# A change to a kernel

A Trainium2 kernel in raw Bass. Each change is traced through the code before it is run; then its result is given, and at the end why.

## The inputs

From the reference program:

~~~python
D_MODEL = 1024
BATCH = 1
SEQ = 256
DEPTH = 2
D_MIX = D_MODEL
RG_WIDTH = D_MIX // 2
RG_BLOCKS = 8
RG_BLOCK = RG_WIDTH // RG_BLOCKS
CONV_W = 4
RG_C = 8.0
A_MIN = 0.9
A_MAX = 0.999
NSA_WIDTH = D_MIX - RG_WIDTH
HEAD_DIM = 64
N_HEADS = NSA_WIDTH // HEAD_DIM
N_KV = 2
HPG = N_HEADS // N_KV
KV_WIDTH = N_KV * HEAD_DIM
ROPE_DIM = HEAD_DIM // 4
ROPE_THETA = 500000.0
CMP_LEN = 32
CMP_STRIDE = 16
CMP_HIDDEN = 2 * HEAD_DIM
SEL_LEN = 64
SEL_TOPN = 16
WINDOW = 512
N_BRANCH = 3
Q_BLOCK = 128
EPS = 1e-6
NEG = -1e30
BIG = 1e30
N_IN = 2 * RG_WIDTH + 2 * NSA_WIDTH + 6 * KV_WIDTH + N_BRANCH * N_HEADS
DEPTH_2 = 1
HEAD = 64
RW_HEADS = 8
RW_DIM = RW_HEADS * HEAD
FOX_HEADS = 8
FOX_DIM = FOX_HEADS * HEAD
MIX_DIM = RW_DIM + FOX_DIM
DECAY_LORA = 64
AAA_LORA = 64
GATE_LORA = 128
RW_SPLITS = (RW_DIM, DECAY_LORA, RW_DIM, RW_DIM, AAA_LORA, GATE_LORA)
RW_COLS = sum(RW_SPLITS)
FOX_SPLITS = (FOX_DIM, FOX_DIM, FOX_DIM, FOX_HEADS)
FOX_COLS = sum(FOX_SPLITS)
N_GROUPS = 8
def setup_inputs(seed=0):
    out = dict(first_inputs(seed))
    for name, value in second_inputs(seed + 1).items():
        if name != "x":
            out[name + "_2"] = value
    return out
def setup_inputs(seed=0):
    import zlib
    import numpy as np
    out = dict(_drawn_inputs(seed))
    spreads = {}
    factors = {'norm_g': 2.908,
     'rg_br': 8.0,
     'rg_bi': 8.0,
     'q_norm_g': 6.112,
     'k_norm_g': 7.866,
     'cmp_pe_k': 8.0,
     'cmp_pe_v': 4.095,
     'rw_w2_2': 64.0,
     'rw_a0_2': 22.24,
     'rw_k_k_2': 200.0,
     'rw_ln_b_2': 172.104,
     'fox_q_norm_w_2': 19.888,
     'fox_k_norm_w_2': 51.471,
     'router_group_b_2': 64.0,
     'router_expert_b_2': 38.632,
     'norm_mix_w_2': 2.886,
     'rw_a2_2': 3.139,
     'rw_k_a_2': 8.0,
     'rw_r_k_2': 4.238,
     'rw_ln_w_2': 59.311,
     'norm_ffn_w_2': 8.0,
     'router_group_w_2': 2.784,
     'router_expert_w_2': 3.023,
     'exp_w_gate_2': 2.804,
     'fox_b_f_2': 3.748}
    for name, (base, spread) in spreads.items():
        noise = np.random.default_rng([zlib.crc32(name.encode()), seed]).standard_normal(out[name].shape)
        drawn = base * np.exp(spread * noise) if base else spread * noise
        out[name] = __import__('jax').numpy.asarray(drawn.astype(out[name].dtype))
    for name, factor in factors.items():
        out[name] = (out[name] * factor).astype(out[name].dtype)
    return out
~~~

## The kernel

This version passes the check below. Parts that the changes do not touch are left out, as marked.

~~~python
from contextlib import ExitStack
import numpy as np
import concourse.bass as bass
from concourse import mybir
F32 = mybir.dt.float32
I32 = mybir.dt.int32
U32 = mybir.dt.uint32
ALU = mybir.AluOpType
ACT = mybir.ActivationFunctionType
AX = mybir.AxisListType
P = 128
T = 256
MT = T // P
D = 1024
KC = D // P
# ... lines 16 to 23 left out
CONV_W = 4
# ... lines 25 to 35 left out
NE = 64
NGROUP, EPG = 8, 8
DE = 512
BLK = 32
# ... lines 40 to 95 left out
def shape(ap, *dims):
    return ap.to_broadcast(list(dims))
def semaphores(nc, ctx, names, suffix=""):
    sems = {n: ctx.enter_context(nc.semaphore(n + suffix)) for n in names}
    nums = sorted(s.num for s in sems.values())
    assert nums == list(range(nums[0], nums[0] + len(nums)))
    return sems, range(nums[0], nums[-1] + 1)
# ... lines 103 to 110 left out
def view(ap, *dims):
    names = "abcd"[:len(dims)]
    return ap.rearrange(f"p ({' '.join(names)}) -> p {' '.join(names)}", **dict(zip(names, dims)))
# ... lines 114 to 123 left out
def layers_part(nc, ctx, a, mem, psum, const):
    slot, loaded = mem["slots"], mem["loaded"]
    X, XN, HT = mem["x"], mem["xn"], mem["ht"]
    arrived, release = mem["arrived"], mem["release"]
    ident, B = const("ident"), psum
# ... lines 129 to 172 left out
    S, layer_sems = semaphores(nc, ctx, names)
# ... lines 174 to 192 left out
    with nc.Block() as block:
        @block.sync
        def _(sp):
# ... lines 196 to 264 left out
        def _(pool):
# ... lines 266 to 292 left out
        def _(act):
            def square(m, done):
                nc.scalar.activation(junk[:, m * D:(m + 1) * D], X[:, m * D:(m + 1) * D], ACT.Square,
                                     accum_out=ss[:, m:m + 1]).then_inc(done, 1)
# ... lines 297 to 299 left out
            def early(dst, src):
                act.dma_start(dst, src).then_inc(mem["rows2_in"], 16)
# ... lines 302 to 312 left out
            with act.Fori(0, DEPTH) as l:
                act.wait_ge(S["rows_transposed"], 1)
                nc.scalar.copy(params_both.rearrange("p l r -> p (l r)"), B[7][:, 0:P]).then_inc(S["both_ready"], 1)
                act.wait_ge(S["both_ready"], 1)
                nc.scalar.copy(params.unsqueeze(1), params_both[:, bass.ds(l, 1)]).then_inc(S["params_ready"], 1)
# ... lines 318 to 326 left out
                for m in range(MT):
                    v = B[7][:, m * 256:(m + 1) * 256].rearrange("p (k d) -> p k d", d=HD)
                    nc.scalar.copy(qk[:, m, 8:10], v[:, 0:2]).then_inc(S["qk_copied"], 1)
                    nc.scalar.copy(vsw[:, m, 0], v[:, 2:4]).then_inc(S["qk_copied"], 1)
                for m in range(MT):
                    act.wait_ge(S["kwvw_done"], m + 1)
                    v = B[m][:, 0:256].rearrange("p (k d) -> p k d", d=HD)
                    nc.scalar.copy(qk[:, m, 10:12], v[:, 0:2]).then_inc(S["qk_copied"], 1)
                    nc.scalar.copy(vsw[:, m, 1], v[:, 2:4]).then_inc(S["qk_copied"], 1)
# ... lines 336 to 342 left out
                for m in range(MT):
                    act.wait_ge(S["qk_transposed"], m + 1)
                    b0, b1 = (B[4], B[5]) if m == 0 else (B[7], B[0])
                    nc.scalar.copy(qt[:, m], b0[:, :].rearrange("p (j t) -> p j t", j=HPG)).then_inc(S["qkt_ready"], 1)
# ... lines 347 to 360 left out
                nc.scalar.copy(kct[:, 0:NB], B[1][:, 256:256 + NB]).then_inc(S["kct_ready"], 1)
# ... lines 362 to 385 left out
                def evacuate(n, groups=None):
                    for g in groups or range(GROUPS[n]):
# ... lines 388 to 391 left out
                        nc.scalar.copy(pt[:, k % NRING], B[k % 2][:, :].rearrange("p (b t) -> p b t", b=4)).then_inc(S["pt_ready"], 1)
                exps(0)
                for m in range(MT):
                    act.wait_ge(S["pc_transposed"], m + 1)
                    nc.scalar.copy(pct[:, m], B[m][:, 0:256].rearrange("p (g t) -> p g t", g=NG)).then_inc(S["pct_ready"], 1)
# ... lines 397 to 404 left out
                for m in range(MT):
                    act.wait_ge(S["yb_transposed"], m + 1)
                    nc.scalar.copy(ybt[:, :, m * P:(m + 1) * P], B[m][:, :].rearrange("p (k t) -> p k t", k=4)).then_inc(S["ybt_ready"], 1)
# ... lines 408 to 412 left out
        def _(pe):
            pe.wait_ge(mem["const_in"], 16)
            with pe.Fori(0, DEPTH) as l:
# ... lines 416 to 418 left out
                for m in range(MT):
                    pe.wait_ge(S["xn_ready"], m + 1)
                    xn = XN[:, m * D:(m + 1) * D].rearrange("p (k c) -> p k c", c=KC)
                    for c in range(KC):
                        t = nc.tensor.transpose(B[2 * m + c // 4][:, c % 4 * P:(c % 4 + 1) * P], xn[:, :, c], ident)
                        if c % 4 == 3:
                            t.then_inc(S["h_transposed"], 1)
                def tokens(m, out, w, cols):
# ... lines 427 to 434 left out
                for m in range(MT):
                    pe.wait_ge(S["ht_ready"], 2 * (m + 1))
                    tokens(m, B[4 + m][:, :], chunk(Q_S, 512), slice(0, 512)).then_inc(S["q_done"], 1)
                pe.wait_ge(mem["rows_in"], 16 * 7 * DEPTH)
                nc.tensor.transpose(B[7][:, 0:P], rows, ident).then_inc(S["rows_transposed"], 1)
# ... lines 440 to 444 left out
                for m in range(MT):
                    tokens(m, B[7][:, m * 256:(m + 1) * 256], kv, slice(256, 512)).then_inc(S["ksvs_done"], 1)
                pe.wait_ge(loaded[KW_S], first_of_two)
                pe.wait_ge(mem["br_loaded"], weights)
                for m in range(MT):
                    tokens(m, B[m][:, 0:NKW], chunk(KW_S, NKW), slice(0, NKW)).then_inc(S["kwvw_done"], 1)
# ... lines 451 to 497 left out
                for m in range(MT):
                    if m:
                        pe.wait_ge(S["sgr_ready"], 1)
                    tokens(m, B[2 * m][:, :], chunk(NSAG_S, 512), slice(0, 512)).then_inc(S["nsag_done"], 1)
# ... lines 502 to 589 left out
        def _(dve):
# ... lines 591 to 593 left out
            with dve.Fori(0, DEPTH) as l:
                after = Chain(dve, S["dve_step"])
                V = nc.vector
                for m in range(MT):
                    dve.wait_ge(mem["first_rstd"], m + 1)
                    V.tensor_scalar(XN[:, m * D:(m + 1) * D], X[:, m * D:(m + 1) * D], rstd[:, m:m + 1], None, ALU.mult)\
                        .then_inc(S["xn_ready"], 1)
                dve.wait_ge(mem["norm_in"], 16)
                for m in range(MT):
                    for b in range(2):
                        dve.wait_ge(S["h_transposed"], 2 * m + b + 1)
                        V.tensor_tensor(ht[:, 4 * b:4 * b + 4, m * P:(m + 1) * P], B[2 * m + b][:, :].rearrange("p (c t) -> p c t", c=4),
                                        shape(norm_g[:, bass.ds(l, 1), 4 * b:4 * b + 4].rearrange("p l c -> p c l"), P, 4, P), ALU.mult)\
                            .then_inc(S["ht_ready"], 1)
# ... lines 608 to 621 left out
                for v in range(2):
                    for g in range(NG):
                        src = B[6][64 * g:64 * g + 64, v * T:(v + 1) * T]
# ... lines 625 to 636 left out
                V.tensor_reduce(ssq, sqk, AX.X, ALU.add).then_inc(S["qk_ss"], 1)
# ... lines 638 to 662 left out
                V.tensor_reduce(ssk[0:NB], kan, AX.X, ALU.add).then_inc(S["kc_ss"], 1)
# ... lines 664 to 682 left out
                xt = xc[:, :, CONV_W - 1:]
                after(V.tensor_scalar(xt, tr, 1.0, None, ALU.add))
                after(V.reciprocal(xt, xt))
                V.tensor_tensor(tr, tr, xt, ALU.mult).then_inc(S["uq_in"], 1)
# ... lines 687 to 693 left out
                for m in range(MT):
# ... lines 695 to 700 left out
                    V.tensor_tensor(cs[:, m], cs[:, m], shape(cmax.unsqueeze(2), P, NH, NB), ALU.subtract).then_inc(S["cmp_shifted"], 1)
# ... lines 702 to 733 left out
                for m in range(MT):
# ... lines 735 to 737 left out
                    V.tensor_tensor(pc[:, m].rearrange("p g (j k) -> p (g j) k", k=32)[:, :, 0:NB], cs[:, m],
                                    shape(one.unsqueeze(1), P, NH, NB), ALU.mult).then_inc(S["pc_ready"], 1)
# ... lines 740 to 771 left out
                dve.sem_clear(layer_sems)
                dve.sem_clear(arrived)
# ... lines 774 to 808 left out
def mixer_part(nc, ctx, a, mem, psum, layout, first, second):
    slot, loaded = mem["slots"], mem["loaded"]
    X, XN, HT = mem["x"], mem["xn"], mem["ht"]
    B = psum
# ... lines 813 to 815 left out
    def const(name):
        at, w = layout[name]
        return const2[:, at - first:at - first + w] if at >= first else mem["const"][:, at:at + w]
    ident = const("ident")
# ... lines 820 to 860 left out
    both = dict(zip(("NT", "N", "NO", "F", "AKT", "P2", "P2T", "P4", "P4T", "P8", "Q"), places))
# ... lines 862 to 873 left out
    S, mixer_sems = semaphores(nc, ctx, names, "_2")
# ... lines 875 to 894 left out
    with nc.Block() as block:
        @block.sync
        def _(sp):
# ... lines 898 to 911 left out
        def _(pool):
            nc.gpsimd.memset(raw[:, :, 0:1], 0.0).then_inc(S["pool_step"], 1)
            steps = [1]
            def inv_root(out, src, scale, eps, ready, n, done):
                pool.wait_ge(ready, n)
                nc.gpsimd.tensor_scalar(out, src, scale, eps, ALU.mult, ALU.add).then_inc(S["pool_step"], 1)
                steps[0] += 1
                pool.wait_ge(S["pool_step"], steps[0])
                nc.gpsimd.tensor_tensor(out, out, const("minus_half")[0:out.shape[0], 0:out.shape[1]], ALU.pow).then_inc(done, 1)
# ... lines 921 to 928 left out
            G.tensor_tensor(rk, rk, shape(params[:, ROW_RK:ROW_RK + CT].unsqueeze(2), P, CT, T), ALU.mult).then_inc(S["rk_ready"], 1)
# ... lines 930 to 935 left out
            for m in range(MT):
                x = X[:, m * D:(m + 1) * D]
                pool.wait_ge(S["fox_taken"], 2 * (m + 1))
                G.tensor_tensor(x, x, XN[:, m * D:(m + 1) * D], ALU.add).then_inc(S["fox_added"], 1)
# ... lines 940 to 956 left out
        def _(act):
            n = [0]
            def small(dst, src):
                act.dma_start(dst, src).then_inc(S["small_in"], 16)
# ... lines 961 to 971 left out
            act.dma_start(gain3, shape(a["norm_ffn_w_2"], P, D)).then_inc(mem["router_in"], 16)
# ... lines 973 to 976 left out
            act.dma_start(b_route[:, NGROUP:], shape(a["router_expert_b_2"], P, NE)).then_inc(mem["router_in"], 16)
            assert n[0] == N_SMALL2
            act.wait_ge(S["params_transposed"], 1)
            nc.scalar.copy(params, B[7][:, 0:NROWS2]).then_inc(S["params_ready"], 1)
            act.wait_ge(S["params_ready"], 1)
            nc.scalar.mul(half_b.rearrange("p a b -> p (a b)"), params[:, ROW_W0:ROW_KK], 0.5).then_inc(S["params_ready"], 1)
            for m in range(MT):
                act.wait_ge(S["fq_done"], m + 1)
                nc.scalar.copy(qk[:, m, 0:NH], view(B[4 + m][:, :], NH, HD)).then_inc(S["qkv_copied"], 1)
            for m in range(MT):
                act.wait_ge(S["fk_done"], m + 1)
                nc.scalar.copy(qk[:, m, NH:], view(B[6 + m][:, :], NH, HD)).then_inc(S["qkv_copied"], 1)
            for m in range(MT):
                act.wait_ge(S["fv_done"], m + 1)
                nc.scalar.copy(v2[:, m], B[m][:, :]).then_inc(S["qkv_copied"], 1)
# ... lines 992 to 995 left out
            nc.scalar.copy(raw[:, 12:14, 1:], view(B[3][:, :], 2, T)).then_inc(S["raw_ready"], 1)
            for b in range(4):
                act.wait_ge(S["rkv_done"], b + 1)
                nc.scalar.copy(raw[:, 2 * b:2 * b + 2, 1:], view(B[b][:, :], 2, T)).then_inc(S["raw_ready"], 1)
            for m in range(MT):
                act.wait_ge(S["qk_transposed"], m + 1)
                nc.scalar.copy(qt[:, :, m * P:(m + 1) * P], view(B[4 + 2 * m][:, :], 4, P)).then_inc(S["qkt_ready"], 1)
                nc.scalar.copy(kt[:, :, m * P:(m + 1) * P], view(B[5 + 2 * m][:, :], 4, P)).then_inc(S["qkt_ready"], 1)
            for b in range(2):
                act.wait_ge(S["rkv_done"], 5 + b)
                nc.scalar.copy(raw[:, 8 + 2 * b:10 + 2 * b, 1:], view(B[b][:, :], 2, T)).then_inc(S["raw_ready"], 1)
# ... lines 1007 to 1009 left out
            for m in range(MT):
# ... lines 1011 to 1015 left out
                for g in range(GROUPS[m]):
# ... lines 1017 to 1020 left out
                    nc.scalar.copy(pt[:, k % 4], view(B[k % 2][:, :], 4, P)).then_inc(S["pt_ready"], 1)
            act.wait_ge(S["kk_inverse"], 1)
            nc.scalar.activation(lc, lc, ACT.Sqrt).then_inc(S["kk_root"], 1)
            for m in range(MT):
                act.wait_ge(S["yf_transposed"], m + 1)
                nc.scalar.copy(yft[:, :, m * P:(m + 1) * P], view(B[4 + m][:, :], 4, P)).then_inc(S["yft_ready"], 1)
            act.wait_ge(S["params_ready"], 2)
            for g, out in enumerate((ld, aa)):
                for i in range(CT):
                    if i % 2 == 0:
                        act.wait_ge(S["lora_mul"], 2 * g + i // 2 + 1)
                    bank = B[(6, 7, 0, 1)[2 * g + i // 2]]
                    nc.scalar.activation(out[:, i], bank[:, i % 2 * T:(i % 2 + 1) * T], ACT.Tanh, bias=half_b[:, g, i:i + 1],
                                         scale=0.5).then_inc(S["lora_tanh"], 1)
            for b in range(2):
                act.wait_ge(S["lora_mul"], 3 + b)
                nc.scalar.copy(gt[:, 2 * b:2 * b + 2], view(B[2 + b][:, :], 2, T)).then_inc(S["gates_ready"], 1)
# ... lines 1038 to 1042 left out
            for j in range(2 * MT):
                act.wait_ge(S["fox_out"], j + 1)
                nc.scalar.copy(XN[:, j * 512:(j + 1) * 512], B[4 + j][:, :]).then_inc(S["fox_taken"], 1)
            def bank(name):
                act.wait_ge(S["item_made"], ORDER.index(name) + 1)
                return B[ORDER.index(name) % 8]
            def take(out, name, *dims):
                src = bank(name)
                nc.scalar.copy(out, view(src[:, 0:int(np.prod(dims))], *dims)).then_inc(S["act_took"], 1)
            def whole(out, name):
                src = bank(name)
                nc.scalar.copy(out, src[:, :]).then_inc(S["act_took"], 1)
# ... lines 1055 to 1072 left out
            src = bank("BONUS")
            nc.scalar.copy(bonus.rearrange("p m h -> p (m h)"), src[:, 0:MT * NH]).then_inc(S["act_took"], 1)
# ... lines 1075 to 1080 left out
            nc.scalar.copy(state[:, 1], view(B[0][:, 256:512], CT, HD)).then_inc(S["state_ready"], 1)
            for q in range(1, NCH - 1):
                m, c = divmod(q, 4)
                act.wait_ge(S["chunk_made"], m + 1)
                nc.scalar.copy(chunks[m][:, c].rearrange("p x i k -> p (x i k)"), B[q][:, :]).then_inc(S["chunk_taken"], 1)
            for m in range(MT):
                act.wait_ge(S["x_added"], 2 * (m + 1))
                nc.scalar.activation(junk[m], X[:, m * D:(m + 1) * D], ACT.Square, accum_out=ss[:, m:m + 1]).then_inc(S["ss_ready"], 1)
        @block.tensor
        def _(pe):
            pe.wait_ge(mem["rows2_in"], 16 * N_ROWS2)
            nc.tensor.transpose(B[7][:, 0:NROWS2], rows[0:NROWS2], ident[0:NROWS2, 0:NROWS2]).then_inc(S["params_transposed"], 1)
            for m in range(MT):
                pe.wait_ge(S["xn_ready"], m + 1)
                xn = XN[:, m * D:(m + 1) * D].rearrange("p (k c) -> p k c", c=KC)
                for c in range(KC):
                    t = nc.tensor.transpose(B[2 * m + c // 4][:, c % 4 * P:(c % 4 + 1) * P], xn[:, :, c], ident)
                    if c % 4 == 3:
                        t.then_inc(S["h_transposed"], 1)
            def chunk(s, width=512):
                return slot[:, s, 0:KC * width].rearrange("p (c n) -> p c n", c=KC)
            def tokens(m, out, w, cols):
# ... lines 1103 to 1109 left out
            for s, uses, bank, done in ((FQ_S, 1, 4, S["fq_done"]), (FK_S, 0, 6, S["fk_done"]), (FV_S, 1, 0, S["fv_done"])):
                pe.wait_ge(loaded[s], 16 * (DEPTH * uses + 1))
                for m in range(MT):
                    pe.wait_ge(S["ht_ready"], 2 * (m + 1) if s != FV_S else 4)
                    if bank + m == 7:
                        pe.wait_ge(S["params_ready"], 1)
                    tokens(m, B[bank + m][:, :], chunk(s), slice(0, 512)).then_inc(done, 1)
# ... lines 1117 to 1222 left out
            def bank(name):
# ... lines 1224 to 1423 left out
            for m in range(MT):
                pe.wait_ge(S["y_ready"], m + 1)
# ... lines 1426 to 1435 left out
        def _(dve):
            V = nc.vector
            after = Chain(dve, S["dve_step"])
            for m in range(MT):
                V.tensor_scalar(XN[:, m * D:(m + 1) * D], X[:, m * D:(m + 1) * D], rstd[:, m:m + 1], None, ALU.mult).then_inc(S["xn_ready"], 1)
            dve.wait_ge(mem["rows2_in"], 16 * N_ROWS2)
            for m in range(MT):
                for b in range(2):
                    dve.wait_ge(S["h_transposed"], 2 * m + b + 1)
                    V.tensor_tensor(ht[:, 4 * b:4 * b + 4, m * P:(m + 1) * P], view(B[2 * m + b][:, :], 4, P),
                                    shape(norm_g[:, 4 * b:4 * b + 4].unsqueeze(2), P, 4, P), ALU.mult).then_inc(S["ht_ready"], 1)
# ... lines 1447 to 1451 left out
            V.tensor_reduce(ssq, sqk, AX.X, ALU.add).then_inc(S["qk_ss"], 1)
# ... lines 1453 to 1473 left out
                    ins = V.tensor_tensor_reduce(out=prob[m][:, h], in0=score_out(m, h), in1=const("causal")[:, (1 - m) * P:], scale=1.0,
                                                 scalar=LOWEST, op0=ALU.add, op1=ALU.max, accum_out=rowmax[:, m, h:h + 1])
# ... lines 1476 to 1535 left out
            def bank(name):
# ... lines 1537 to 1544 left out
            for u in range(2):
                src = bank(f"N{u}")
# ... lines 1547 to 1550 left out
            for m in range(MT):
                dve.wait_ge(*taken(ORDER.index("N1")))
                V.tensor_tensor(W[m]["F"], W[m]["NT"], shape(const("eye").unsqueeze(1), P, NH, CHUNK), ALU.add).then_inc(S["scaled"], 1)
# ... lines 1554 to 1569 left out
                took(V.tensor_copy(W[m]["Q"], bank(f"Q{m}")))
# ... lines 1571 to 1601 left out
            def variance(m):
                after(V.tensor_tensor(sq_of(m), y_of(m), y_of(m), ALU.mult))
                V.tensor_reduce(of_tile(var, m), sq_of(m), AX.X, ALU.add).then_inc(S["y_var"], 1)
                after(V.tensor_tensor(flat_y(m), flat_y(m), ln_w, ALU.mult))
            def normed(m):
# ... lines 1607 to 1609 left out
                V.tensor_tensor(flat_y(m), flat_y(m), bonus_v[m], ALU.add).then_inc(S["y_ready"], 1)
# ... lines 1611 to 1630 left out
            for m in range(MT):
                for h in range(2):
                    dve.wait_ge(S["out_done"], 2 * m + h + 1)
                    x = X[:, m * D + h * 512:m * D + (h + 1) * 512]
                    V.tensor_tensor(x, x, B[OUT_BANK[m][h]][:, :], ALU.add).then_inc(S["x_added"], 1)
    nc.all_engine_barrier(sems_to_clear=mixer_sems)
def router_memory(mem):
    w = mem["router"]
    return (view(w[:, 0:KC * (NGROUP + NE)], KC, NGROUP + NE), w[:, KC * (NGROUP + NE):],
            mem["region"][:, REGION - CONST3:], mem["region"][:, REGION - D - CONST3:REGION - CONST3])
NBUF = 3
NSORT = 2 * T
def expert_slots(mem):
    slot, spare = mem["slots"], mem["region"][:, 0:3 * SLOT].rearrange("p (s n) -> p s n", s=3)
    gate, up, down = ((slot[:, x], slot[:, y], spare[:, i]) for i, (x, y) in enumerate(((0, 5), (1, 2), (4, 3))))
    wide = lambda group: [w.rearrange("p (c n) -> p c n", c=KC) for w in group]
    return wide(gate), wide(up), [w.rearrange("p (j n) -> p j n", j=DE // P) for w in down]
def load_first_experts(sp, a, mem, parts):
# ... lines 1649 to 1655 stand in the diff
def experts_part(nc, ctx, a, mem, psum, layout, second):
    X, XN, HT = mem["x"], mem["xn"], mem["ht"]
    arrived, release = mem["arrived"], mem["release"]
    B = psum
    room = carve(mem["region"][:, 3 * SLOT:REGION - CONST3])
    w_route, b_route, const3, gain = router_memory(mem)
    def const(name):
        at, w = layout[name]
        return const3[:, at - second:at - second + w] if at >= second else mem["const"][:, at:at + w]
    ident = const("ident")
    rstd = mem["rstd"]
    logit = room(MT, NGROUP + NE)
# ... lines 1668 to 1673 left out
    gate_of, place = room(MT, NE), room(MT, NE)
    count, start = room(NE), room(NE)
    fullest, over = room(1), room(T // BLK)
    sel_gate = room(MT, P)
    xt = [room(KC, BLK) for _ in range(NBUF)]
    sgt = [room(MT, P) for _ in range(NBUF)]
    th, hid, hidt = room(P), room(P), room(P)
    y = room(256)
    sorted_flat = room(KC * (NSORT + BLK))
    x_sorted = view(sorted_flat, KC, NSORT + BLK)
    iota_sorted = sorted_flat[:, 0:NSORT]
    room_h = carve(HT[:, :])
    sel = room_h(MT, NSORT)
    pick, member, rank_at, hit = room_h(MT, 2, NE), room_h(MT, NE), room_h(MT, NE), room_h(MT, 2, NE)
    ht = view(HT[:, :], KC, T)
    xn = view(XN[:, :], MT, P, KC)
# ... lines 1690 to 1700 stand in the diff
    assert NE == 1 + NBUF * ROUNDS + 3
    def arrive(eng, name):
        eng.drain().then_inc(arrived, 1)
        eng.wait_ge(release[name], 1)
        eng.sem_clear(release[name])
    with nc.Block() as block:
        @block.sync
        def _(sp):
            def into(e, name):
                return a[name][0, e:e + 1] if isinstance(e, int) else a[name][0, bass.ds(e, 1)]
            def load_hidden(e, used, b):
                sp.wait_ge(Q["gate_done"], used)
                sp.dma_start(w_gate[b], into(e, "exp_w_gate_2").rearrange("a (p c) n -> p (a c) n", c=KC)).then_inc(gate_in[b], 16)
                sp.wait_ge(Q["up_done"], used)
# ... lines 1715 to 1721 stand in the diff
                    for i in range(NBUF):
# ... lines 1723 to 1728 stand in the diff
            sp.wait_ge(S["passes_ready"], 1)
# ... lines 1730 to 1740 stand in the diff
            nc.gpsimd.iota(iota_sorted, [[1, NSORT]], channel_multiplier=0, allow_small_or_imprecise_dtypes=True).then_inc(S["iota_ready"], 1)
            pool.wait_ge(S["start_ready"], 1)
            nc.gpsimd.tensor_copy(start_at[:, :], start[0:1]).then_inc(S["start_known"], 1)
            pool.wait_ge(S["pick_ready"], MT)
            nc.gpsimd.memset(x_sorted[:, :, NSORT:], 0.0).then_inc(S["pad_ready"], 1)
            def window(e, b, used):
                if used is not None:
                    pool.wait_ge(Q["up_done"], used)
                at = pool.value_load(start_at[0:1, e:e + 1] if isinstance(e, int) else start_at[0:1, bass.ds(e, 1)], min_val=0, max_val=NSORT)
                nc.gpsimd.tensor_copy(xt[b], x_sorted[:, :, bass.ds(at, BLK)]).then_inc(Q["xt_ready"], 1)
# ... lines 1751 to 1753 left out
            pool.wait_ge(S["passes_ready"], 1)
            n = pool.value_load(passes[0:1, 0:1], min_val=1, max_val=T // BLK)
            with pool.Fori(0, n):
                window(0, 0, None)
                pool.wait_ge(Q["back_ready"], 4)
                window(1, 1, None)
                window(2, 2, None)
                with pool.Fori(0, ROUNDS) as k:
                    for i in range(NBUF):
                        window(k * NBUF + 3 + i, i, k * NBUF + 1 + i)
                window(NE - 1, (NE - 1) % NBUF, NE - NBUF)
                nc.gpsimd.tensor_scalar(start[0:1], start[0:1], float(BLK), float(NSORT), ALU.add, ALU.min).then_inc(Q["start_step"], 1)
                pool.wait_ge(Q["start_step"], 1)
                nc.gpsimd.tensor_copy(start_at[:, :], start[0:1]).then_inc(Q["start_step"], 1)
                pool.wait_ge(Q["start_step"], 2)
                arrive(pool, "pool")
        @block.scalar
        def _(act):
            for m in range(MT):
# ... lines 1773 to 1782 stand in the diff
                                     accum_out=group_sum[:, m:m + 1]).then_inc(S["group_ready"], 1)
            act.wait_ge(S["gap_ready"], 2)
            nc.scalar.activation(second_gate, gap, ACT.Exp).then_inc(S["gates_exp"], 1)
            for i in range(4):
                act.wait_ge(S["front_made"], i + 1)
                nc.scalar.copy(x_sorted[:, 2 * i:2 * i + 2, 0:T], view(B[4 + i][:, :], 2, T)).then_inc(S["front_ready"], 1)
            def step(e, b, tail=True):
                act.wait_ge(Q["gate_done"], e + 1)
                nc.scalar.activation(th, B[4][:, 0:P], ACT.Tanh, scale=0.5).then_inc(Q["gate_tanh"], 1)
                if tail:
                    finish(e)
                else:
                    for i in range(4):
                        act.wait_ge(Q["back_made"], i + 1)
                        nc.scalar.copy(x_sorted[:, 2 * i:2 * i + 2, T:NSORT], view(B[6 + i % 2][:, :], 2, T)).then_inc(Q["back_ready"], 1)
                act.wait_ge(Q["sgt_made"], e + 1)
                nc.scalar.copy(sgt[b].rearrange("p m t -> p (m t)"), B[6][:, 0:T]).then_inc(Q["sgt_ready"], 1)
            def finish(e):
                act.wait_ge(Q["hid_transposed"], e)
                nc.scalar.copy(hidt, B[7][:, 256:256 + P]).then_inc(Q["hidt_ready"], 1)
                act.wait_ge(Q["down_done"], e)
                nc.scalar.copy(y, B[7][:, 0:256]).then_inc(Q["y_ready"], 1)
            act.wait_ge(S["passes_ready"], 1)
            n = act.value_load(passes[0:1, 0:1], min_val=1, max_val=T // BLK)
            with act.Fori(0, n):
                step(0, 0, tail=False)
                with act.Fori(0, ROUNDS) as k:
                    for b in (1, 2, 0):
                        step(k * NBUF + (b or NBUF), b)
# ... lines 1812 to 1817 stand in the diff
            for m in range(MT):
                pe.wait_ge(S["xn_ready"], m + 1)
                for c in range(KC):
                    t = nc.tensor.transpose(B[2 * m + c // 4][:, c % 4 * P:(c % 4 + 1) * P], xn[:, m, :, c], ident)
                    if c % 4 == 3:
                        t.then_inc(S["h_transposed"], 1)
            for m in range(MT):
                pe.wait_ge(S["ht_ready"], 2 * m + 2)
                pe.wait_ge(mem["router_in"], 16 * 6)
# ... lines 1827 to 1832 stand in the diff
            nc.tensor.matmul(B[5][:, NE:2 * NE], const("ones"), member[:, 0], start=False, stop=True)
            nc.tensor.matmul(B[5][:, 2 * NE:3 * NE], const("ones"), member[:, 0], start=True, stop=False)
            nc.tensor.matmul(B[5][:, 2 * NE:3 * NE], const("ones"), member[:, 1], start=False, stop=True).then_inc(S["ranked"], 1)
            def gather(bank, i, at, done):
                for c in (2 * i, 2 * i + 1):
                    for m in range(MT):
                        mm = nc.tensor.matmul(B[bank][:, c % 2 * T:(c % 2 + 1) * T], xn[:, m, :, c], sel[:, m, at:at + T], start=m == 0, stop=m == MT - 1)
                mm.then_inc(done, 1)
            pe.wait_ge(S["pick_ready"], MT)
# ... lines 1842 to 1851 stand in the diff
                pe.wait_ge(Q["hid_ready"], e + 1)
                nc.tensor.transpose(B[7][:, 256:256 + P], hid, ident).then_inc(Q["hid_transposed"], 1)
            def down(e, u, use):
                pe.wait_ge(Q["hidt_ready"], e + 1)
                pe.wait_ge(down_in[u], use * 16)
                for k in range(4):
                    for j in range(4):
                        mm = nc.tensor.matmul(B[7][BLK * j:BLK * (j + 1), 0:256], hidt[:, BLK * k:BLK * (k + 1)], w_down[u][:, k, j * 256:(j + 1) * 256],
                                              start=k == 0, stop=k == 3, tile_position=(0, BLK * j))
                mm.then_inc(Q["down_done"], 1)
            def gates(e):
                pe.wait_ge(Q["sel_ready"], e + 1)
# ... lines 1864 to 1870 stand in the diff
                    for j in range(4):
# ... lines 1872 to 1878 stand in the diff
                pe.wait_ge(Q["xt_ready"], e + 1)
                if tail:
                    pe.wait_ge(Q["hid_ready"], e)
                into_hidden(b, 4, w_gate, Q["gate_done"])
                if tail:
                    turn(e - 1)
                pe.wait_ge(up_in[b], use * 16)
                into_hidden(b, 5, w_up, Q["up_done"])
                if tail:
                    down(e - 1, before, last_use)
                    pe.wait_ge(Q["sgt_ready"], e)
                else:
                    for i in range(4):
                        if i > 1:
                            pe.wait_ge(Q["back_ready"], i - 1)
                        gather(6 + i % 2, i, T, Q["back_made"])
                    pe.wait_ge(Q["back_ready"], 4)
                gates(e)
                if tail:
# ... lines 1898 to 1904 stand in the diff
                with pe.Fori(0, ROUNDS) as k:
                    step(k * NBUF + 1, 1, k + 1, k + 1)
                    step(k * NBUF + 2, 2, k + 1, k + 1)
                    step(k * NBUF + 3, 0, k + 2, k + 1)
                for e in range(NE - 3, NE):
# ... lines 1910 to 1916 stand in the diff
            V = nc.vector
            after = Chain(dve, S["dve_step"])
            dve.wait_ge(mem["router_in"], 16 * 6)
            for m in range(MT):
                tile = slice(m * D, (m + 1) * D)
                V.scalar_tensor_tensor(XN[:, tile], X[:, tile], rstd[:, m:m + 1], gain, ALU.mult, ALU.mult).then_inc(S["xn_ready"], 1)
            dve.wait_ge(S["scored"], 1)
            after(V.tensor_tensor(logit, view(B[4][:, 0:MT * 72], MT, 72), shape(b_route.unsqueeze(1), P, MT, 72), ALU.add))
            for m in range(MT):
                ins = V.max(top[:, m], logit[:, m, 0:NGROUP])
# ... lines 1927 to 1930 left out
            V.tensor_scalar(neg_top, top[:, :, 0], -1.0, None, ALU.mult).then_inc(S["gap_ready"], 1)
            after(V.tensor_copy(top_f.rearrange("p m k -> p (m k)"), index[:, 0:MT * 8]))
            iota = const("iota")
# ... lines 1934 to 1940 left out
            after(V.tensor_reduce(chosen, of_group, AX.X, ALU.add))
# ... lines 1942 to 1947 left out
            V.tensor_tensor(gap, best[:, :, 1], best[:, :, 0], ALU.subtract).then_inc(S["gap_ready"], 1)
# ... lines 1949 to 1954 left out
            V.tensor_tensor(member, pick[:, :, 0], pick[:, :, 1], ALU.add).then_inc(S["member_ready"], 1)
            dve.wait_ge(S["group_ready"], MT)
            dve.wait_ge(S["gates_exp"], 1)
# ... lines 1958 to 1962 left out
            dve.wait_ge(S["iota_ready"], 1)
            dve.wait_ge(S["ranked"], 1)
# ... lines 1965 to 1982 left out
            after(V.tensor_scalar(over, iota[:, 0:T // BLK], float(BLK), fullest, ALU.mult, ALU.is_lt))
            after(V.tensor_reduce(fullest, over, AX.X, ALU.add))
            after(V.tensor_scalar(passes[:, 0:1], fullest[0:1], 1.0, None, ALU.mult))
            V.tensor_scalar(passes[:, 1:2], fullest[0:1], -1.0, None, ALU.add).then_inc(S["passes_ready"], 1)
# ... lines 1987 to 1992 left out
            def select(e):
                for m in range(MT):
                    p = place[:, m, e:e + 1] if isinstance(e, int) else place[:, m, bass.ds(e, 1)]
                    g = gate_of[:, m, e:e + 1] if isinstance(e, int) else gate_of[:, m, bass.ds(e, 1)]
                    ins = V.tensor_scalar(sel_gate[:, m], const("slot_of"), p, g, ALU.is_equal, ALU.mult)
# ... lines 1998 to 2007 left out
            dve.wait_ge(S["passes_ready"], 1)
            n = dve.value_load(passes[0:1, 0:1], min_val=1, max_val=T // BLK)
            with dve.Fori(0, n):
                select(0)
                step(0)
                with dve.Fori(0, ROUNDS) as k:
                    for i in range(1, NBUF + 1):
                        step(k * NBUF + i)
                for e in range(NE - 3, NE):
# ... lines 2017 to 2022 stand in the diff
                for weights in gate_in + up_in + down_in:
                    dve.sem_clear(weights)
# ... lines 2025 to 2035 stand in the diff
    with ctx:
        def sbuf(name, width):
            return ctx.enter_context(nc.sbuf_tensor(name, [P, width], F32))
        def sem(name):
            return ctx.enter_context(nc.semaphore(name))
        mem = {
            "slots": sbuf("weight_slots", NSLOT * SLOT)[:, :].rearrange("p (s n) -> p s n", s=NSLOT),
            "x": sbuf("tokens", MT * D),
            "xn": sbuf("normed_tokens", MT * D),
            "ht": sbuf("normed_features", KC * T),
            "const": sbuf("const_rows", first),
            "region": sbuf("work_region", REGION)[:, :],
            "router": sbuf("router_weights", (KC + 1) * (NGROUP + NE))[:, :],
# ... lines 2049 to 2054 left out
            "gate_in": [sem(f"gate_in_{b}") for b in range(NBUF)],
            "up_in": [sem(f"up_in_{b}") for b in range(NBUF)],
            "down_in": [sem(f"down_in_{b}") for b in range(NBUF)],
# ... lines 2058 to 2061 left out
        for n in ("rows_in", "small_in", "br_loaded", "norm_in", "rows2_in", "router_in", "first_ss", "first_step", "first_rstd", "const_in", "zeroed", "stored"):
            mem[n] = sem(n)
        def const(name):
            at, w = layout[name]
            return mem["const"][:, at:at + w]
        banks = [ctx.enter_context(nc.psum_tensor(f"bank{i}", [P, 512], F32)) for i in range(8)]
# ... lines 2068 to 2076 left out
        if "experts" not in parts:
            with nc.Block() as block:
                @block.sync
                def _(sp):
                    sp.dma_start(a["out"].rearrange("b (m p) n -> p (b m) n", p=P), mem["x"][:, :].rearrange("p (m n) -> p m n", m=MT)).then_inc(mem["stored"], 16)
                    sp.wait_ge(mem["stored"], 16)
# ... lines 2083 to 2099 left out
~~~

## The check

Each version is built for the chip and then run in the instruction-level simulator with its race detector on. The run must end, and the outputs must be finite and agree with the reference within bounds. A version can fail by a data race, a semaphore race, a deadlock, NaN or inf, wrong values, a read of memory that it has not written, or a refusal by the build. The simulator fills memory that was never written with NaN and refuses most reads of bytes that still belong to an earlier tile. The race detector takes semaphore waits and drains, with what follows from them, as order. Queue order serves between TensorE's matmuls and transposes, except in the row-tile case below; on another engine it does not order a compute instruction's write after an earlier compute instruction's read, whatever the distance. It also counts as data races, when nothing orders them, two engines on one PSUM bank and 32-partition quadrant, reads included; two matmuls from different row tiles of one tiling mode into one bank and quadrant; and two Pool instructions in which different Q7 cores both read or both write the same 16 partitions, the cores being counted from each operand's start partition. A wait on an engine's compute instruction covers its earlier compute instructions. Most reads of SBUF or PSUM bytes last written under another tensor's name are refused, padding included.

## Change 1, to the kernel above

~~~diff
--- before.py
+++ after.py
@@ -1649,7 +1649,7 @@
     buffers = dict(zip(("gate", "up", "down"), expert_slots(mem)))
     for name, e in parts:
         src = a[f"exp_w_{name}_2"][0, e]
-        src = src.rearrange("(p j) n -> p j n", p=P) if name == "down" else src.rearrange("(p c) n -> p c n", c=KC)
+        src = src.rearrange("(j p) n -> p j n", p=P) if name == "down" else src.rearrange("(p c) n -> p c n", c=KC)
         sp.dma_start(buffers[name][e], src).then_inc(mem[name + "_in"][e], 16)
 EARLY = [("up", 0), ("down", 0), ("gate", 1), ("gate", 0)]
 LATE = [("up", 1), ("down", 1), ("gate", 2), ("up", 2), ("down", 2)]
@@ -1690,11 +1690,11 @@
     index = ctx.enter_context(nc.sbuf_tensor("router_index", [P, 2 * MT * 8], U32))
     passes = ctx.enter_context(nc.sbuf_tensor("pass_count", [1, 2], I32))
     start_at = ctx.enter_context(nc.sbuf_tensor("expert_start", [1, NE], I32))
-    S, _ = semaphores(nc, ctx, """xn_ready h_transposed ht_ready routed gap_ready group_ready
-        gates_exp member_ready ranked passes_ready acc_ready dve_step scored stored iota_ready start_ready start_known
+    S, _ = semaphores(nc, ctx, """xn_ready h_transposed ht_ready gap_ready group_ready
+        gates_exp member_ready ranked passes_ready dve_step scored stored iota_ready start_ready start_known
         pick_ready front_made front_ready pad_ready""".split(), "_3")
     Q, pass_sems = semaphores(nc, ctx, """sel_ready xt_ready sgt_made sgt_ready gate_done gate_tanh up_done hid_half hid_ready
-        hid_transposed hidt_ready down_done y_ready combined back_made back_ready pass_step start_step""".split(), "_e")
+        hid_transposed hidt_ready down_done y_ready sums_done act_result vec_result back_made back_ready pass_step start_step""".split(), "_e")
     gate_in, up_in, down_in = mem["gate_in"], mem["up_in"], mem["down_in"]
     w_gate, w_up, w_down = expert_slots(mem)
     ROUNDS = (NE - 1 - NBUF) // NBUF
@@ -1715,7 +1715,7 @@
                 sp.dma_start(w_up[b], into(e, "exp_w_up_2").rearrange("a (p c) n -> p (a c) n", c=KC)).then_inc(up_in[b], 16)
             def load_down(e, used, b):
                 sp.wait_ge(Q["down_done"], used)
-                sp.dma_start(w_down[b], into(e, "exp_w_down_2").rearrange("a (p j) n -> p (a j) n", p=P)).then_inc(down_in[b], 16)
+                sp.dma_start(w_down[b], into(e, "exp_w_down_2").rearrange("a (j p) n -> p (a j) n", p=P)).then_inc(down_in[b], 16)
             def rest_of_pass():
                 load_hidden(3, 1, 0)
                 with sp.Fori(0, ROUNDS) as k:
@@ -1723,6 +1723,10 @@
                         load_hidden(k * NBUF + 4 + i, k * NBUF + 2 + i, (4 + i) % NBUF)
                         load_down(k * NBUF + 3 + i, k * NBUF + 1 + i, (3 + i) % NBUF)
                 load_down(NE - 1, NE - NBUF, (NE - 1) % NBUF)
+                for m in range(MT):
+                    sp.wait_ge(Q["act_result"], 2 * (m + 1))
+                    sp.wait_ge(Q["vec_result"], 2 * (m + 1))
+                    sp.dma_start(a["out"][0, m * P:(m + 1) * P], X[:, m * D:(m + 1) * D]).then_inc(S["stored"], 16)
                 arrive(sp, "sp")
             load_first_experts(sp, a, mem, LATE[2:])
             rest_of_pass()
@@ -1730,11 +1734,10 @@
             n = sp.value_load(passes[0:1, 0:1], min_val=1, max_val=T // BLK)
             with sp.If(n > 1):
                 with sp.Fori(1, n):
+                    sp.wait_ge(S["stored"], 16 * MT)
+                    sp.sem_clear(S["stored"])
                     load_first_experts(sp, a, mem, EARLY + LATE)
                     rest_of_pass()
-            for m in range(MT):
-                sp.wait_ge(S["routed"], m + 1)
-                sp.dma_start(a["out"][0, m * P:(m + 1) * P], X[:, m * D:(m + 1) * D]).then_inc(S["stored"], 16)
             sp.wait_ge(S["stored"], 16 * MT)
         @block.gpsimd
         def _(pool):
@@ -1773,10 +1776,6 @@
                 for b in range(2):
                     act.wait_ge(S["h_transposed"], 2 * m + b + 1)
                     nc.scalar.copy(ht[:, 4 * b:4 * b + 4, m * P:(m + 1) * P], view(B[2 * m + b][:, :], 4, P)).then_inc(S["ht_ready"], 1)
-            act.wait_ge(S["ht_ready"], 2 * MT)
-            zeros = const("causal")[:, 0:P]
-            for j in range(4):
-                nc.scalar.copy(view(B[j][:, :], 4, P), shape(zeros.unsqueeze(1), P, 4, P)).then_inc(S["acc_ready"], 1)
             act.wait_ge(S["gap_ready"], 1)
             for m in range(MT):
                 nc.scalar.activation(exp_junk[:, m], logit[:, m, 0:NGROUP], ACT.Exp, bias=neg_top[:, m:m + 1],
@@ -1812,6 +1811,10 @@
                 for e in range(NE - 3, NE):
                     step(e, e % NBUF)
                 finish(NE)
+                act.wait_ge(Q["sums_done"], 1)
+                for m in range(MT):
+                    for j in (0, 1):
+                        nc.scalar.copy(X[:, m * D + j * 256:m * D + (j + 1) * 256], B[j][:, m * 256:(m + 1) * 256]).then_inc(Q["act_result"], 1)
                 arrive(act, "act")
         @block.tensor
         def _(pe):
@@ -1827,6 +1830,10 @@
                 for c in range(KC):
                     mm = nc.tensor.matmul(B[4][:, m * 72:(m + 1) * 72], ht[:, c, m * P:(m + 1) * P], w_route[:, c], start=c == 0, stop=c == KC - 1)
             mm.then_inc(S["scored"], 1)
+            for j in range(4):
+                for m in range(MT):
+                    tokens = X[:, m * D + j * 256:m * D + (j + 1) * 256]
+                    nc.tensor.matmul(B[j][:, m * 256:(m + 1) * 256], ident, tokens, start=m == 0, stop=False, skip_group_check=True)
             pe.wait_ge(S["member_ready"], 1)
             nc.tensor.matmul(B[5][:, 0:NE], const("before"), member[:, 0], start=True, stop=True)
             nc.tensor.matmul(B[5][:, NE:2 * NE], const("before"), member[:, 1], start=True, stop=False)
@@ -1842,10 +1849,9 @@
             for i in range(4):
                 gather(4 + i, i, 0, S["front_made"])
             def into_hidden(u, bank, w, done):
-                every_fourth = w[u].rearrange("p c (f j) -> p c j f", j=4)
                 for c in range(KC):
                     for j in range(4):
-                        mm = nc.tensor.matmul(B[bank][BLK * j:BLK * (j + 1), 0:P], xt[u][:, c], every_fourth[:, c, j],
+                        mm = nc.tensor.matmul(B[bank][BLK * j:BLK * (j + 1), 0:P], xt[u][:, c], w[u][:, c, j * P:(j + 1) * P],
                                               start=c == 0, stop=c == KC - 1, tile_position=(0, BLK * j))
                 mm.then_inc(done, 1)
             def turn(e):
@@ -1864,7 +1870,7 @@
                 for m in range(MT):
                     t = nc.tensor.transpose(B[6][:, m * P:(m + 1) * P], sel_gate[:, m], ident)
                 t.then_inc(Q["sgt_made"], 1)
-            def combine(e, u):
+            def combine(e, u, done=None):
                 pe.wait_ge(Q["y_ready"], e + 1)
                 pe.wait_ge(Q["sgt_ready"], e + 1)
                 for m in range(MT):
@@ -1872,7 +1878,8 @@
                         r = slice(BLK * j, BLK * (j + 1))
                         mm = nc.tensor.matmul(B[j][:, m * 256:(m + 1) * 256], sgt[u][r, m], y[r], start=False, stop=True,
                                               skip_group_check=True, tile_position=(BLK * j, 0))
-                mm.then_inc(Q["combined"], 1)
+                if done:
+                    mm.then_inc(done, 1)
             def step(e, b, use, last_use, tail=True):
                 before = (b + NBUF - 1) % NBUF
                 pe.wait_ge(gate_in[b], use * 16)
@@ -1898,7 +1905,6 @@
                     combine(e - 1, before)
             pe.wait_ge(S["passes_ready"], 1)
             n = pe.value_load(passes[0:1, 0:1], min_val=1, max_val=T // BLK)
-            pe.wait_ge(S["acc_ready"], 4)
             pe.wait_ge(S["front_ready"], 4)
             with pe.Fori(0, n):
                 step(0, 0, 1, 0, tail=False)
@@ -1910,7 +1916,7 @@
                     step(e, e % NBUF, e // NBUF + 1, (e - 1) // NBUF + 1)
                 turn(NE - 1)
                 down(NE - 1, (NE - 1) % NBUF, (NE - 1) // NBUF + 1)
-                combine(NE - 1, (NE - 1) % NBUF)
+                combine(NE - 1, (NE - 1) % NBUF, Q["sums_done"])
                 arrive(pe, "pe")
         @block.vector
         def _(dve):
@@ -2017,6 +2023,10 @@
                     step(e, follow=e < NE - 1)
                 V.tensor_scalar(place, place, float(-BLK), None, ALU.add).then_inc(Q["pass_step"], 1)
                 dve.wait_ge(Q["pass_step"], 1)
+                dve.wait_ge(Q["sums_done"], 1)
+                for m in range(MT):
+                    for j in (2, 3):
+                        V.tensor_copy(X[:, m * D + j * 256:m * D + (j + 1) * 256], B[j][:, m * 256:(m + 1) * 256]).then_inc(Q["vec_result"], 1)
                 dve.drain()
                 dve.wait_ge(arrived, 4)
                 dve.sem_clear(pass_sems)
@@ -2025,11 +2035,6 @@
                 dve.sem_clear(arrived)
                 for name in ("sp", "pool", "act", "pe"):
                     dve.sem_inc(release[name], 1)
-            for m in range(MT):
-                for j in range(4):
-                    x = X[:, m * D + j * 256:m * D + (j + 1) * 256]
-                    ins = V.tensor_tensor(x, x, B[j][:, m * 256:(m + 1) * 256], ALU.add)
-                ins.then_inc(S["routed"], 1)
 def program(nc, a, layout, ends, parts=("layers", "mixer", "experts")):
     first, second = ends
     ctx = ExitStack()
~~~

### Trace

1. Hunks in order.
- `load_first_experts`: down source becomes `(j p) n -> p j n`.
- Semaphore lists: `routed`, `acc_ready` and `combined` go; `sums_done`, `act_result` and `vec_result` come, in the per-pass set Q.
- `load_down`: same layout change.
- `rest_of_pass`: waits on both result semaphores, then DMAs X to `out`, incrementing `stored`.
- Later passes: wait for and clear `stored`; the final store loop goes.
- ACT: zero fill of banks 0-3 goes; at pass end it copies banks 0, 1 into X.
- PE: identity matmuls of X seed banks 0-3; `into_hidden` reads contiguous columns; `combine` increments only on request; the `acc_ready` wait goes; the last combine increments `sums_done`.
- DVE: at pass end it copies banks 2, 3 into X; the final add goes.

2. Does the hidden permutation stay consistent? Block j of `into_hidden` now writes hidden unit 128j+f at column f, partitions 32j..32j+31. After the transpose, `hidt[:, BLK*k:BLK*(k+1)]` holds unit 128k+p on partition p. `w_down[u][:, k]` under `(j p)` holds row 128k+p. They match: for k=3, p=5 both give unit 389. Both down loaders changed, so experts 0-2 and the later ones agree. In `"a (j p) n -> p (a j) n"`, a has size 1 and its step, 512 rows, is 4 times j's 128 rows, so the merge is regular. The operand `w[u][:, c, j * P:(j + 1) * P]` is [128,128] with unit step. Gate and up use one order, and the work between them is elementwise.

3. Are the seeds right in the has_written bits? For j=0: m=0 has `start=True`, writes columns 0:256 and clears the bank in four quadrants, since M is 128. m=1 has `start=False`; its columns 256:512 have clear bits, so it overwrites. The Trainium skill's PSUM page says just this, and recommends an identity matmul for a nonzero seed. Afterwards all 512 columns have set bits and every `combine` with `start=False` adds. Stale transposes from `h_transposed` disappear. Banks 1-3 go the same way, and no later printed writer with a start flag touches them: the gathers and `into_hidden` use 4-7, the ranks use 5.

4. Is the seed value right? `ident.T @ X[:, m*D+j*256 ...]` gives token rows by 256 columns. `combine` adds `sgt[r, m].T @ y[r]`, tokens by the same 256 columns. The old result was X plus the sum; the new one begins from X. All operands are fp32 and 256 columns fit half a bank. X was last changed before the mixer's closing `nc.all_engine_barrier`, and `ident` is in the constants already used for the transposes.

5. Can a seed overwrite banks 0-3 while ACT still reads them? ACT's four copies into `ht` increment `ht_ready`. Before m=1's router matmuls, PE executes `pe.wait_ge(S["ht_ready"], 2 * m + 2)`, which is 4. The seeds come after `scored`, hence after all four reads. The removed ACT wait guarded only the zero fill.

6. Does removing `acc_ready` leave a row-tile hazard between the full-array seed and `tile_position=(BLK * j, 0)`? The seeds precede the rank matmuls, whose `ranked` increment DVE awaits before `passes_ready`, and PE awaits `passes_ready` before any combine. That wait chain covers the seeds. Within `combine`, row tile j writes only bank j.

7. Did `combined` protect `y` or `sgt`? In trip e, PE runs down(e-1), gates(e), combine(e-1). ACT writes `y` for expert e-1 after `down_done` reaches e, which covers combine(e-2), the last reader. At e=1 there is no reader in this pass. ACT writes `sgt[b]` for e after `sgt_made` reaches e+1, covering combine(e-3) and even combine(e-2). At the tail, down(63) follows combine(62). Neither buffer needed `combined`. Any wait on it in the left-out DVE lines cannot be seen.

8. Is `sums_done` a full completion? It is on the last matmul, m=1, j=3. The TensorE page says matmuls end in program order even across tiles, and the check lets a wait cover earlier instructions. ACT then reads banks 0 and 1, DVE banks 2 and 3: no shared bank. PE next goes to `arrive`. A PSUM collision is excluded here.

9. Are X's writers ordered with its readers in pass 1? DVE's first read of X feeds `xn_ready`, and PE's seed read precedes `sums_done`; both are before the copies. ACT writes columns 0:512 of each tile, DVE 512:1024, so they are disjoint. For m=0 SP waits for 2 and 2: exactly j=0,1 on ACT and j=2,3 on DVE. For m=1 it waits for 4 and 4. Each counter has one engine adding in order, so no other increment satisfies the first wait.

10. What happens with n=2? DVE waits for `arrived` 4, and SP arrives only after its result waits, so `dve.sem_clear(pass_sems)` clears nothing still awaited. ACT and PE drain before arriving and DVE drains itself. The banks are not cleared, so pass 2 adds to X plus pass 1; copying overwrites X, without adding X twice. Could pass 2 overwrite X during the pass 1 store? SP waits for `stored` 32 before reloading weights; PE needs `gate_in[0]` 16 from that reload, and X is rewritten only after pass 2's `sums_done`. The store is complete by then, and the two writes to `out` are ordered too.

11. Is clearing `stored` sound? Both DMAs have given 16 each when the wait for 32 passes; only SP issues, waits and clears. The next stores bring 32 again. For n=1 the If is skipped and the final wait sees 32; for n=3 each trip clears one complete set. There is one wait for the full sum, so mixed partial counts do not matter.

12. Can the end of a pass hang? SP issues all loads through `load_down(NE - 1, ...)` before its result waits. PE's last combine needs `y_ready` 64 from `finish(NE)`, which precedes ACT's `sums_done` wait. DVE waits after its last step. DVE releases everyone after four arrivals, none of which needs release first. No cycle.

13. Build matters: Q grows by two names, S shrinks by two, so the semaphore total is unchanged. DVE and ACT read fp32 PSUM into fp32 SBUF, which is legal. The name `tokens` in the PE block is local. No SBUF is added.

14. Weighing: no fault found in the printed lines. The riskiest new access is the overwrite of X in a second pass against the outstanding store, closed by `sp.wait_ge(S["stored"], 16 * MT)` ahead of the weight reload. The remaining doubt is a hidden use of a removed semaphore. The forecast is a pass.

Verdict before the run: it passes the check (chance of passing: 88 in 100).

### Result

The version passed the check. It also gave the right result on a Trainium2 chip.

## Why change 1 passed

A near version failed with a data race:

~~~text
PsumBankConflict: PSUM bank conflict (core 0): DVE READ(bank2) and the earlier PE WRITE(bank2) both use PSUM bank 2, partitions 0-31, and nothing orders them: the earlier instruction is PE instruction #8745 and engine DVE is only synchronized with PE instructions through #8742.
Prior Instruction I-5402 :  PE Matmult out=[dt.float32@bank2_set+256:[[512, 128], [1, 256]]] in=[dt.float32@work_region_set+1346459:[[20800, 32], [1, 256]], dt.float32@work_region_set+1345435:[[20800, 32], [1, 128]]] start_tensor_calc=False stop_tensor_calc=True tile_size=(32, 128) tile_position=(64, 0) 
[cut]
~~~

From that version to this one:

~~~diff
--- before.py
+++ after.py
@@ -1812,6 +1812,6 @@
                     step(e, e % NBUF)
                 finish(NE)
-                for m in range(MT):
-                    act.wait_ge(Q["sums_done"], m + 1)
+                act.wait_ge(Q["sums_done"], 1)
+                for m in range(MT):
                     for j in (0, 1):
                         nc.scalar.copy(X[:, m * D + j * 256:m * D + (j + 1) * 256], B[j][:, m * 256:(m + 1) * 256]).then_inc(Q["act_result"], 1)
@@ -1834,5 +1834,5 @@
                 for m in range(MT):
                     tokens = X[:, m * D + j * 256:m * D + (j + 1) * 256]
-                    nc.tensor.matmul(B[j][:, m * 256:(m + 1) * 256], ident, tokens, start=True, stop=True)
+                    nc.tensor.matmul(B[j][:, m * 256:(m + 1) * 256], ident, tokens, start=m == 0, stop=False, skip_group_check=True)
             pe.wait_ge(S["member_ready"], 1)
             nc.tensor.matmul(B[5][:, 0:NE], const("before"), member[:, 0], start=True, stop=True)
@@ -1879,6 +1879,6 @@
                         mm = nc.tensor.matmul(B[j][:, m * 256:(m + 1) * 256], sgt[u][r, m], y[r], start=False, stop=True,
                                               skip_group_check=True, tile_position=(BLK * j, 0))
-                    if done:
-                        mm.then_inc(done, 1)
+                if done:
+                    mm.then_inc(done, 1)
             def step(e, b, use, last_use, tail=True):
                 before = (b + NBUF - 1) % NBUF
@@ -2024,6 +2024,6 @@
                 V.tensor_scalar(place, place, float(-BLK), None, ALU.add).then_inc(Q["pass_step"], 1)
                 dve.wait_ge(Q["pass_step"], 1)
-                for m in range(MT):
-                    dve.wait_ge(Q["sums_done"], m + 1)
+                dve.wait_ge(Q["sums_done"], 1)
+                for m in range(MT):
                     for j in (2, 3):
                         V.tensor_copy(X[:, m * D + j * 256:m * D + (j + 1) * 256], B[j][:, m * 256:(m + 1) * 256]).then_inc(Q["vec_result"], 1)
~~~

The place most easily broken is the hand-over of banks 0-3 at the end of a pass. The last `combine` runs m=0, j=0..3, then m=1, j=0..3, and each bank j holds both token tiles. The single `mm.then_inc(done, 1)` after both loops, met by `wait_ge(Q["sums_done"], 1)`, therefore covers all eight matmuls before ACT reads banks 0, 1 and DVE banks 2, 3.

The near version incremented after each m and waited for `m + 1`. Its message synchronizes DVE through #8742 and names PE #8745, with output `bank2_set+256` and `tile_position=(64, 0)`: m=1, j=2. Counting back, #8742 is m=0, j=3, the first increment. DVE likely read columns 0:256 of bank 2 for m=0. Disjoint columns do not help: the check and the PSUM page forbid two engines on one bank and quadrant.

The near version's seeds also differed. With `start=True` for both m, the second clears the bits of the whole bank, by the PSUM page. The first combine would then overwrite X's seed for m=0. The message does not show this. Here `start=m == 0` keeps both seeds.

In a second pass, `sp.wait_ge(S["stored"], 16 * MT)` before the weight reload keeps X intact during the store.

The trace in hindsight. The forecast was right. Step 8 decided it: `sums_done` sits on m=1, j=3, so no write to banks 0-3 is outstanding when the copies begin. Step 3 closed the seed bits, and steps 9 to 11 the stores. Step 7 left one doubt, a use of `combined` in the left-out DVE lines; the passing build and run settle that no such use breaks this version. The printed material does not say how many passes the test needed, so the reasoning for n=2 in step 10 rests on code alone.

To carry over. When results are copied out of PSUM tile by tile, check that the producer's increment follows its last write to the whole bank and quadrant, not just to the columns read, or that its later writes there wait for the copy. When two seeds share a bank and quadrant, check that only the first one issued there clears the bits.
